# A change to a kernel

A Trainium2 kernel in Tile. Each change is traced through the code before it is run; then its result is given, and at the end why.

## The inputs

From the reference program:

~~~python
D_MODEL = 1024
BATCH = 1
SEQ = 128
DEPTH = 2
DEC_BATCH = 1
DEC_SEQ = 512
PAST_LEN = 256
GRID_W = 64
H_A = 4
DH_A = 64
W_A = H_A * 2 * DH_A
H_B = 8
P_B = 64
G_B = 2
N_B = 64
DI_B = H_B * P_B
CONV_K = 5
CONV_DIM = DI_B + 2 * G_B * N_B
SSD_CHUNK = 128
H_C = 8
DH_C = 64
W_C = H_C * DH_C
NA_KH = 8
NA_KW = 16
N_BRANCH = 3
ROPE_BASE = 10000.0
Q_BLOCK = 128
EPS = 1e-6
IN_SIZES = (W_A, W_A, W_A, W_A,
            DI_B, CONV_DIM, 2 * H_B,
            W_C, W_C, W_C, W_C,
            N_BRANCH * D_MODEL)
IN_COLS = sum(IN_SIZES)
kernel_name = 'hybrid_diffattn_ssd_natten_prefix_step'
_first_inputs = setup_inputs
_narrow_inputs = setup_inputs
~~~

## The kernel

This version passes the check below. Parts that the changes do not touch are left out, as marked.

~~~python
from contextlib import ExitStack
from itertools import chain
import math
import numpy as np
import concourse.bass as bass
import concourse.tile as tile
from concourse import mybir
F32 = mybir.dt.float32
F32R = mybir.dt.float32r
AF = mybir.ActivationFunctionType
ALU = mybir.AluOpType
AX = mybir.AxisListType
PSUM = bass.MemoryType.PSUM
DRAM = bass.MemoryType.DRAM
DEPTH = 2
NT = 640
EPS = 1e-6
NEG = -1e30
SWAP = [(i + 16) % 32 for i in range(32)]
CA_Q, CA_K, CA_V, CA_G = 0, 512, 1024, 1536
CB_Z, CB_X, CB_DT = 2048, 2560, 3328
CC_Q, CC_K, CC_V, CC_G = 3344, 3856, 4368, 4880
C_M = 5392
FEAT = [c + 128 * i for c, n in ((CB_X, 6), (CA_K, 4), (CA_Q, 4), (CA_G, 4), (CC_V, 4), (CC_K, 4), (CC_Q, 4), (CC_G, 4), (C_M, 24))
        for i in range(n)]
FEAT_AT = {c: i for i, c in enumerate(FEAT)}
L1 = (0,)
LA = ((), (1, 2), (3,), (4, 5, 6, 7))
L2 = ()
LC = ((0,), (1,), (2, 3), (4, 5, 6, 7))
MA = ((0,), (), (1,), (2, 3))
M_ID, M_TF, M_TB, M_LE, M_GE, M_ONE = range(6)
def host_layout(inp):
    f = np.float32
    a = {}
    A = np.ascontiguousarray
# ... lines 37 to 69 left out
    tab = np.full((DEPTH, 16, 8, 3, 4, 15, 8), NEG, f)
    first = [[-1, 0, 1, 2], [1, 2, 3, 4], [5, 6, 7, 8]]
    for v in range(3):
        i = [0, 1, 3][v]
        for c16 in range(16):
            col = 16 * i + c16
            s0 = min(max(col - 8, 0), 48)
            for kb in range(4):
                for kc in range(8):
                    k = 8 * first[v][kb] + kc
                    if s0 <= k < s0 + 16:
                        tab[:, c16, :, v, kb, :, kc] = rpb[:, :, :, k - col + 15]
# ... lines 82 to 86 left out
    for p in range(128):
        d = p % 64
        ang = ((pos // 64) if d < 32 else (pos % 64)).astype(f) * inv[d % 16]
        cos[p] = np.cos(ang)
        sin[p] = np.sin(ang) * (f(-1) if d % 32 < 16 else f(1))
    a["rope"] = np.stack([cos, sin], axis=1)
    r, c = np.arange(128)[:, None], np.arange(128)[None, :]
    a["masks"] = A(np.stack([r == c, r > c, r < c, r <= c, r >= c, r + c >= 0]).astype(f).transpose(1, 0, 2))
    return a
OUTS = {
    "y": (8, 128, NT),
    "nkd": (DEPTH, 4, 128, 128),
    "nvd": (DEPTH, 128, 512),
# ... lines 100 to 103 left out
class Net:
    def __init__(self, nc, tc, a, o, dump=None):
        self.nc, self.tc, self.a, self.o = nc, tc, a, o
        self.dump = dump or (lambda *_: None)
    def pool(self, name, bufs=1, side="right", space=None):
        kw = dict(name=name, bufs=bufs, reuse_waits="tile")
        if space is None:
            kw["side"] = side
        else:
            kw["space"] = space
        return self.tc.tile_pool(**kw)
    def dma(self, out, in_):
        self.nc.sync.dma_start(out=out, in_=in_)
    def weights(self, src, k, n):
        nc = self.nc
        view = lambda t: t[:, 0:k * n].rearrange("p (k n) -> p k n", k=k)
        raw = view(self.wraw.tile([128, 1056], F32, tag="raw", name="raw"))
        self.dma(raw, src)
        hi = view(self.whi.tile([128, 1056], F32R, tag="hi", name="hi"))
        lo = view(self.wlo.tile([128, 1056], F32R, tag="lo", name="lo"))
        nc.scalar.activation(hi, raw, AF.Copy)
        nc.vector.tensor_tensor(out=lo, in0=raw, in1=hi, op=ALU.subtract)
        next(self.side, None)
        return hi, lo
    def w_part(self, l, m, part):
        return self.weights(self.a["w_feat"][l, m, :, 4 * part:4 * part + 4], 4, 128)
    def w_in(self, l, c):
        return self.weights(self.a["w_feat"][l, FEAT_AT[c]], 8, 128)
    def bank(self):
        return self.mm.tile([128, 512], F32, tag="mm", name="mm")
    def feat(self, w, rhs, evac, m=0, halves=(0, 1), part=None):
        nc = self.nc
        if part is not None:
            rhs = rhs[4 * part:4 * part + 4]
        K = len(rhs)
        for half in halves:
            ps = self.bank()[:, 0:320]
            for k in range(K):
                wh, wl = (t[:, k, m * 128:(m + 1) * 128] for t in w)
                rh, rl = (t[:, half * 320:(half + 1) * 320] for t in rhs[k])
                for n, (s, r) in enumerate(((wh, rh), (wh, rl), (wl, rh))):
                    nc.tensor.matmul(ps, lhsT=s, rhs=r, start=(k == 0 and n == 0), stop=(k == K - 1 and n == 2))
            evac(half, ps)
    def tok(self, w, t, n):
        nc = self.nc
        ps = self.bank()[:, 0:n]
        for k in range(8):
            hi, lo = w[k // 4]
            th, tl = (x[:, t * 128:(t + 1) * 128] for x in self.h[k])
            wh, wl = hi[:, k % 4, 0:n], lo[:, k % 4, 0:n]
            for q, (s, r) in enumerate(((th, wh), (th, wl), (tl, wh))):
                nc.tensor.matmul(ps, lhsT=s, rhs=r, start=(k == 0 and q == 0), stop=(k == 7 and q == 2))
        return ps
    def rstd(self, pool, ps, scale, n, eps_scale=1.0):
        nc = self.nc
        v = pool.tile([128, n], F32, tag=f"rv{n}", name="rv")
        nc.vector.tensor_scalar(out=v, in0=ps, scalar1=scale, scalar2=EPS, op0=ALU.mult, op1=ALU.add)
        r = pool.tile([128, n], F32, tag=f"rs{n}", name="rs")
        nc.gpsimd.tensor_tensor(out=r, in0=v, in1=self.mhalf[:, 0:n], op=ALU.pow)
        return r
    def colsum(self, ps, sq, n0):
        for t in range(5):
            self.nc.tensor.matmul(ps[:, n0 + t:n0 + t + 1], lhsT=sq[:, t * 128:(t + 1) * 128], rhs=self.ones[:, 0:1],
                                  start=True, stop=True)
    def load(self, names):
        for k in names:
            self.sm[k] = self.const.tile(list(self.a[k].shape), F32, name=k)
            self.dma(self.sm[k], self.a[k])
    def load_first(self):
        nc, a, c = self.nc, self.a, self.const
        self.sm = {}
        self.load(["cc", "masks", "b_ada", "norm_g"])
        self.masks = self.sm["masks"]
        cc = self.sm["cc"]
        self.ident = self.masks[:, M_ID, :]
        self.ones = self.masks[:, M_ONE, :]
        self.mhalf = c.tile([128, 8], F32, name="mhalf")
        nc.vector.memset(self.mhalf, -0.5)
        self.sc = c.tile([128, 8, 32], F32, name="sc")
        nc.vector.memset(self.sc, 0.0)
        th = c.tile([128, 8, 2], F32, name="cth")
        nc.scalar.activation(th, cc, AF.Tanh, scale=0.5)
        nc.vector.tensor_scalar(out=th, in0=th, scalar1=0.5, scalar2=0.5, op0=ALU.mult, op1=ALU.add)
        nc.vector.tensor_tensor(out=self.sc[:, :, 0:2], in0=th, in1=cc, op=ALU.mult)
    def load_rest(self):
        nc, c = self.nc, self.const
        self.load(["conv_w", "conv_b", "dt_bias", "a_log", "d_skip", "lam", "subln", "ssd_g", "final_g", "rope"])
        self.rope = self.sm["rope"]
        self.trir = c.tile([128, 2, 128], F32R, name="trir")
        self.onesr = c.tile([10, 128], F32R, name="onesr")
        nc.vector.tensor_copy(self.onesr, self.ones[0:10, :])
        self.five = c.tile([10, 5], F32, name="five")
        nc.vector.tensor_tensor(out=self.five, in0=self.ident[0:10, 0:5], in1=self.ident[0:10, 5:10], op=ALU.add)
        nc.vector.tensor_copy(self.trir, self.masks[:, M_TF:M_TB + 1, :])
    def ada_part(self, src, bias, dst, raws, p, pp):
        nc = self.nc
        ps = pp.tile([128, 512], F32, tag="ada", name="ada")[:, 0:256]
        for k in range(8):
            raw = raws()
            self.dma(raw.rearrange("p (s n) -> p s n", s=src(k).shape[1]), src(k))
            for g in range(4):
                nc.tensor.matmul(ps[32 * g:32 * g + 32, :], lhsT=self.sc[:, k, :], rhs=raw[:, 256 * g:256 * g + 256],
                                 start=(k == 0), stop=(k == 7))
            yield
        sb = p.tile([128, 256], F32, tag="asb", name="asb", bufs=1)
        nc.scalar.activation(sb, ps, AF.Copy)
        pt = pp.tile([128, 512], F32, tag="ada", name="adat").rearrange("p (b n) -> p b n", b=4)
        for b in range(2):
            nc.tensor.transpose(pt[:, b, :], sb[:, b * 128:(b + 1) * 128], self.ident)
        nc.vector.tensor_tensor(out=dst.rearrange("p (g b) e -> p b g e", b=2),
                                in0=pt[:, 0:2, :].rearrange("p b (g c) -> p b g c", g=4)[:, :, :, 0:2],
                                in1=bias.rearrange("p (g b) -> p b g", b=2).unsqueeze(3).to_broadcast([128, 2, 4, 2]), op=ALU.add)
    def ada(self, l, out, raws, p, pp):
        nc = self.nc
        for c in range(2):
            t = self.const.tile([128, 2, 4, 2], F32, name=f"ss{l}{c}")
            bias = p.tile([128, 8], F32, tag="ab", name="ab", bufs=1)
            nc.vector.tensor_copy(bias.rearrange("p (s b) -> p s b", s=2),
                                  self.sm["b_ada"][:, l, 0:16].rearrange("p (s c b) -> p s c b", s=2, c=2)[:, :, c])
            yield from self.ada_part(
                lambda k: self.a["w_ada"][l, 0:2, k, :, 512 * c:512 * c + 512].rearrange("s p n -> p s n"), bias,
                t.rearrange("p s b e -> p (s b) e"), raws, p, pp)
            ng = self.sm["norm_g"][:, l, 4 * c:4 * c + 4].unsqueeze(2).to_broadcast([128, 4, 2])
            nc.vector.scalar_tensor_tensor(out=t[:, 1], in0=t[:, 1], scalar=1.0, in1=ng, op0=ALU.add, op1=ALU.mult)
            out.append(t)
    def ada_gate(self, l, out, raws, p, pp):
        g = self.const.tile([128, 8, 2], F32, name=f"gate{l}")
        yield from self.ada_part(lambda k: self.a["w_ada"][l, 2, k].rearrange("p (s n) -> p s n", s=2),
                                 self.sm["b_ada"][:, l, 16:24], g, raws, p, pp)
        self.nc.vector.tensor_scalar(out=g, in0=g, scalar1=0.5, scalar2=None, op0=ALU.mult)
        out.append(g)
    def rms_x(self, x, half, pool, pp):
        nc = self.nc
        h0 = half * 320
        h = slice(h0, h0 + 320)
        acc = pool.tile([128, 320], F32, tag="acc", name="acc", bufs=2)
        nc.scalar.activation(acc, x[0][:, h], AF.Square)
        for k in range(1, 8):
            sq = pool.tile([128, 320], F32, tag="sq", name="sq", bufs=2)
            nc.scalar.activation(sq, x[k][:, h], AF.Square)
            nc.vector.tensor_tensor(out=acc, in0=acc, in1=sq, op=ALU.add)
        at = (0, 128, 192)
        ps = pp.tile([128, 512], F32, tag="ms", name="ms", bufs=1)
        v = pool.tile([128, 3], F32, tag="v", name="v", bufs=2)
        r = pool.tile([128, 3], F32, tag="r", name="r", bufs=2)
        for i, c in enumerate(at):
            nc.tensor.matmul(ps[:, i:i + 1], lhsT=acc[:, c:c + 128], rhs=self.ones[:, 0:1], start=True, stop=True)
        nc.vector.tensor_scalar(out=v, in0=ps[:, 0:3], scalar1=1.0 / 1024, scalar2=EPS, op0=ALU.mult, op1=ALU.add)
        nc.gpsimd.tensor_tensor(out=r, in0=v, in1=self.mhalf[:, 0:3], op=ALU.pow)
        rb = pp.tile([128, 512], F32, tag="rb", name="rb", bufs=2)[:, 0:320]
        d = pool.tile([128, 320], F32, tag="d", name="d", bufs=2)
        for i, c in enumerate(at):
            own = slice(0, 128) if i < 2 else slice(64, 128)
            nc.vector.tensor_scalar(out=d[:, c + own.start:c + 128], in0=self.ident[:, own], scalar1=r[:, i:i + 1], scalar2=None,
                                    op0=ALU.mult)
        nc.tensor.matmul(rb, lhsT=self.ones, rhs=d, start=True, stop=True)
        return rb
    def norm(self, l, x, half, ss, p, pp):
        self.norm_part(l, x, half, ss, self.rms_x(x, half, p, pp), range(8), p)
    def norm_part(self, l, x, half, ss, rb, ks, p):
        nc = self.nc
        h = slice(half * 320, half * 320 + 320)
        for k in ks:
            t = p.tile([128, 320], F32, tag="t", name="t", bufs=4)
            hi, lo = (v[:, h] for v in self.h[k])
            for e, s in (((0, slice(0, 128)), (1, slice(128, 320))) if half == 0 else ((1, slice(0, 320)),)):
                shift, scale = (ss[k // 4][:, i, k % 4, e:e + 1] for i in range(2))
                nc.vector.scalar_tensor_tensor(out=t[:, s], in0=x[k][:, h][:, s], scalar=scale, in1=rb[:, s], op0=ALU.mult,
                                               op1=ALU.mult)
                nc.scalar.activation(hi[:, s], t[:, s], AF.Identity, bias=shift)
                nc.vector.scalar_tensor_tensor(out=lo[:, s], in0=t[:, s], scalar=shift, in1=hi[:, s], op0=ALU.add,
                                               op1=ALU.subtract)
    def gate_in(self, l, c, p):
        nc = self.nc
        th = p.tile([128, NT], F32, tag="gate", name="gate")
        def evac(half, ps):
            t = th[:, half * 320:half * 320 + 320]
            nc.scalar.activation(t, ps, AF.Tanh, scale=0.5)
            nc.vector.scalar_tensor_tensor(out=t, in0=t, scalar=1.0, in1=ps, op0=ALU.add, op1=ALU.mult)
        self.feat(self.w_in(l, c), self.h, evac)
        return th
    def put_y(self, m, y):
        nc = self.nc
        hi, lo = self.y[m]
        nc.scalar.activation(hi, y, AF.Copy)
        nc.vector.tensor_tensor(out=lo, in0=y, in1=hi, op=ALU.subtract)
    def diff_v(self, l, hp, p):
        nc, a, o = self.nc, self.a, self.o
        vh = p.tile([128, 6, 256], F32R, tag="vh", name="vh")
        vl = p.tile([128, 6, 256], F32R, tag="vl", name="vl")
        vx = p.tile([128, 256], F32, tag="vx", name="vx")
        vr = p.tile([128, 2, 256], F32, tag="vr", name="vr")
        self.dma(vr, a["cvd"][l, :, :, hp * 256:(hp + 1) * 256])
        nc.scalar.activation(vh[:, 4:6, :], vr, AF.Copy)
        nc.vector.tensor_tensor(out=vl[:, 4:6, :], in0=vr, in1=vh[:, 4:6, :], op=ALU.subtract)
        w = [self.weights(a["w_v"][l, hp, i], 4, 256) for i in range(2)]
        for t in range(5):
            ps = self.tok(w, t, 256)
            if t == 0:
                nc.scalar.activation(vx, ps, AF.Copy)
                self.dma(o["nvd"][l, :, hp * 256:(hp + 1) * 256], vx)
            else:
                nc.scalar.activation(vh[:, t - 1, :], ps, AF.Copy)
                nc.vector.tensor_tensor(out=vl[:, t - 1, :], in0=ps, in1=vh[:, t - 1, :], op=ALU.subtract)
        return vh, vl, vx
    def diff_prep(self, l, p, cp):
        nc = self.nc
        lam_init = 0.8 - 0.6 * math.exp(-0.3 * l)
        lm = p.tile([128, 8], F32, name="lm")
        lt = p.tile([128, 2, 64], F32, name="lt")
        lv = self.sm["lam"][:, l]
        nc.vector.tensor_tensor(out=lt, in0=lv[:, 0:2], in1=lv[:, 2:4], op=ALU.mult)
        nc.vector.tensor_reduce(out=lm[:, 0:2], in_=lt, axis=AX.X, op=ALU.add)
# ... lines 317 to 319 left out
        sg = cp.tile([128, 1], F32, tag="sg", name="sg")
        nc.vector.tensor_scalar(out=sg, in0=self.sm["subln"][:, l:l + 1], scalar1=0.5 * (1.0 - lam_init), scalar2=None,
                                op0=ALU.mult)
        return lm[:, 5:6], sg
    def lat_part(self, half):
        return (slice(128, 320), slice(0, 192)) if half == 0 else (slice(0, 320), slice(192, 512))
    def rope_in(self, l, c, out, ctx, p):
        nc = self.nc
        def evac(half, ps):
            s, d = self.lat_part(half)
            n = d.stop - d.start
            if half == 0:
                nc.scalar.activation(ctx, ps[:, 0:128], AF.Copy)
            sh = p.tile([128, 320], F32, tag="sh", name="sh", bufs=2)[:, 0:n]
            nc.vector.tensor_tensor(out=out[:, d], in0=ps[:, s], in1=self.rope[:, 0, d], op=ALU.mult)
            nc.vector.stream_shuffle(sh, ps[:, s], mask=SWAP)
            nc.gpsimd.tensor_tensor(out=sh, in0=sh, in1=self.rope[:, 1, d], op=ALU.mult)
            nc.vector.tensor_tensor(out=out[:, d], in0=out[:, d], in1=sh, op=ALU.add)
        self.feat(self.w_in(l, c), self.h, evac)
    def diff_kq(self, l, h, p):
        nc, a, o = self.nc, self.a, self.o
        half = (slice(0, 64), slice(64, 128))
        ks = [p.tile([128, 768], F32R, tag=f"ks{m}", name="ks", bufs=2) for m in range(2)]
        qh = [p.tile([128, 512], F32R, tag=f"qh{m}", name="qh", bufs=2) for m in range(2)]
        ql = [p.tile([128, 512], F32R, tag=f"ql{m}", name="ql", bufs=2) for m in range(2)]
        kx = p.tile([128, 128], F32, tag="kx", name="kx", bufs=2)
        qx = p.tile([128, 128], F32, tag="qx", name="qx", bufs=2)
        kr = p.tile([128, 768], F32, tag="kr", name="kr")
# ... lines 348 to 354 left out
        qr = p.tile([128, 512], F32, tag="qr", name="qr")
        self.rope_in(l, CA_Q + 128 * h, qr, qx, p)
        for m in range(2):
            qd = p.tile([128, 512], F32, tag="qd", name="qd", bufs=2)
# ... lines 359 to 363 left out
    def diff_attn(self, l, h, v, kq, nlam, p, cp, ps, pp, after_ctx):
# ... lines 365 to 369 left out
        of = cp.tile([128, NT], F32, tag="of", name="of", bufs=4)
        zz = cp.tile([128, 5, 2], F32, tag="zz", name="zz", bufs=2)
        def soft(s, n, t):
            st = p.tile([128, 4], F32, tag="st", name="st", bufs=3)
            e = [p.tile([128, 768], F32, tag=f"e{m}", name="e", bufs=1)[:, 0:n] for m in range(2)]
            nc.vector.tensor_reduce(out=st[:, 0:2], in_=s, axis=AX.X, op=ALU.max)
            nc.vector.tensor_scalar(out=st[:, 0:2], in0=st[:, 0:2], scalar1=-0.125, scalar2=None, op0=ALU.mult)
            for m in range(2):
                nc.scalar.activation(e[m], s[:, m], AF.Exp, bias=st[:, m:m + 1], scale=0.125, accum_out=zz[:, t, m:m + 1])
            nc.vector.reciprocal(st[:, 2:3], zz[:, t, 1:2])
            nc.vector.tensor_scalar(out=st[:, 3:4], in0=st[:, 2:3], scalar1=zz[:, t, 0:1], scalar2=nlam, op0=ALU.mult,
                                    op1=ALU.mult)
            nc.vector.scalar_tensor_tensor(out=e[0], in0=e[1], scalar=st[:, 3:4], in1=e[0], op0=ALU.mult, op1=ALU.add)
            return e[0]
        def bank3():
            return ps.tile([128, 1536], F32, tag="s", name="s")
# ... lines 386 to 389 left out
        pt = pp.tile([128, 4, 128], F32, tag="t", name="t")
        nc.tensor.transpose(pt[:, 0, :], e, self.ident)
        px = p.tile([128, 128], F32, tag="px", name="px")
        nc.scalar.activation(px, pt[:, 0, :], AF.Copy)
        ov = pp.tile([128, 512], F32, tag="o", name="o")
# ... lines 395 to 397 left out
        for qp in range(2):
            ph = p.tile([128, 6, 256], F32R, tag="ph", name="ph")
            pl = p.tile([128, 6, 256], F32R, tag="pl", name="pl")
            for qi in range(2):
# ... lines 402 to 414 left out
                for b in range(2):
                    pt = pp.tile([128, 4, 128], F32, tag="t", name="t")
# ... lines 417 to 422 left out
            ov = pp.tile([128, 512], F32, tag="o", name="o")
# ... lines 424 to 430 left out
    def diff_norm(self, att, cp, pp):
        nc = self.nc
        of, zz = att
        sq = cp.tile([128, NT], F32, tag="diag", name="sq")
        nc.scalar.activation(sq, of, AF.Square)
        ov = pp.tile([128, 512], F32, tag="o", name="o")
        self.colsum(ov, sq, 0)
        rz = cp.tile([128, 5], F32, tag="rz", name="rz")
        nc.vector.reciprocal(rz, zz[:, :, 0])
        ms = cp.tile([128, 5], F32, tag="ms", name="ms")
# ... lines 441 to 444 left out
        rr = cp.tile([128, 2, 5], F32R, tag="rr", name="rr")
# ... lines 446 to 449 left out
        d = cp.tile([128, NT], F32R, tag="diag", name="rows")[0:10]
# ... lines 451 to 453 left out
    def diff_out(self, l, h, att, d, g, sg, pp):
        nc = self.nc
        of, zz = att
        for half in range(2):
            ps = pp.tile([128, 512], F32, tag="o", name="o")[:, 0:320]
            nc.tensor.matmul(ps, lhsT=self.onesr, rhs=d[:, half * 320:(half + 1) * 320], start=True, stop=True)
            t = of[:, half * 320:half * 320 + 320]
            nc.vector.scalar_tensor_tensor(out=t, in0=t, scalar=sg, in1=ps, op0=ALU.mult, op1=ALU.mult)
        nc.gpsimd.tensor_tensor(out=of, in0=of, in1=g, op=ALU.mult)
        self.dump(f"ya{l}_{h}", of)
        self.put_y(h, of)
    def ssd(self, l):
        nc, a, o, sm = self.nc, self.a, self.o, self.sm
        with ExitStack() as es:
            p = es.enter_context(self.pool("ssd"))
            pa = es.enter_context(self.pool("ps_a", space=PSUM))
            def bank(tag, bufs=1):
                return pa.tile([128, 512], F32, tag=tag, name=tag, bufs=bufs)
            cw = p.tile([128, 6, 5], F32, name="cw")
            cb = p.tile([128, 6], F32, name="cb")
            nc.vector.tensor_scalar(out=cw, in0=sm["conv_w"][:, l], scalar1=0.5, scalar2=None, op0=ALU.mult)
            nc.vector.tensor_scalar(out=cb, in0=sm["conv_b"][:, l], scalar1=0.5, scalar2=None, op0=ALU.mult)
            gz = p.tile([128, 4], F32, name="gz")
            nc.vector.tensor_scalar(out=gz, in0=sm["ssd_g"][:, l], scalar1=0.5, scalar2=None, op0=ALU.mult)
            ds = p.tile([128, 8], F32, name="ds")
            nc.vector.tensor_tensor(out=ds, in0=sm["d_skip"][:, l, 0:8], in1=sm["d_skip"][:, l, 8:16], op=ALU.add)
            xt = p.tile([128, 5, 512], F32, name="xt")
            bt = p.tile([128, 5, 128], F32, name="bt")
            bf = p.tile([128, NT], F32, name="bf")
            cf = p.tile([128, NT], F32, name="cf")
            sz = p.tile([128, 5, 512], F32, name="sz")
            dt = p.tile([128, 5, 16], F32, name="dt")
            with self.pool("conv") as q:
                pads = [None] * 4
                def xbc(m, half, w):
                    if half == 0:
                        pad = pads[m % 4] = self.stage.tile([128, 648], F32, tag=("th", "ac")[m % 2], name="pad")
# ... lines 491 to 493 left out
                    def evac_sum(half, ps):
                        t = self.pre[m]
                        for s, d in ((((0, 128), (2, 130)), ((128, 320), (134, 326))) if half == 0 else (((0, 320), (326, 646)),)):
                            nc.vector.tensor_tensor(out=pad[:, d[0]:d[1]], in0=ps[:, s[0]:s[1]],
                                                    in1=t[:, 320 * half + s[0]:320 * half + s[1]], op=ALU.add)
                    def evac(half, ps):
                        if half == 0:
                            nc.scalar.activation(pad[:, 2:130], ps[:, 0:128], AF.Copy)
                            nc.scalar.activation(pad[:, 134:326], ps[:, 128:320], AF.Copy)
                        else:
                            nc.scalar.activation(pad[:, 326:646], ps, AF.Copy)
# ... lines 505 to 512 left out
                for m in range(6):
# ... lines 514 to 520 left out
                    if m < 4:
                        v = q.tile([128, NT], F32, tag="v", name="v", bufs=2)
# ... lines 523 to 531 left out
                    th = q.tile([128, NT], F32, tag="cth", name="cth", bufs=2)
# ... lines 533 to 555 left out
            ab = p.tile([128, 5, 16], F32, name="ab")
            nc.vector.scalar_tensor_tensor(out=ab, in0=dt, scalar=-1.0, in1=dt, op0=ALU.mult, op1=ALU.max)
            nc.scalar.activation(ab, ab, AF.Exp, scale=-1.0)
            sr = p.tile([128, 5, 16], F32, name="sr")
# ... lines 560 to 562 left out
            s2 = p.tile([128, 5, 16], F32, name="s2")
# ... lines 564 to 571 left out
            aa = p.tile([128, 16], F32, name="aa")
            nc.scalar.activation(aa, sm["a_log"][:, l], AF.Exp)
            la = p.tile([128, 5, 16], F32, name="la")
            nc.vector.scalar_tensor_tensor(out=la, in0=dt, scalar=-1.0, in1=aa.unsqueeze(1).to_broadcast([128, 5, 16]),
                                           op0=ALU.mult, op1=ALU.mult)
            lh = p.tile([128, 5, 16], F32R, name="lh")
            ll = p.tile([128, 5, 16], F32R, name="ll")
# ... lines 579 to 585 left out
            ex = p.tile([128, 6, 5, 8], F32, name="ex")
            nc.scalar.activation(ex.rearrange("p a b c -> p (a b c)"), dps[:, 0:240], AF.Exp)
            wd = p.tile([128, 2, 5, 8], F32, name="wd")
            for d in range(2):
                nc.vector.tensor_tensor(out=wd[:, d], in0=ex[:, d], in1=dt[:, :, d * 8:d * 8 + 8], op=ALU.mult)
            dd = p.tile([128, 2, 5, 4], F32, name="dd")
            nc.vector.tensor_copy(dd[0:64], ex[0:64, 4:6, :, 0:4])
            nc.vector.tensor_copy(dd[64:128], ex[64:128, 4:6, :, 4:8])
            hs = p.tile([128, 4, 2, 256], F32, name="hs")
            self.dma(hs[:, 0, 0, :], a["st"][l, :, 0, :])
            self.dma(hs[:, 3, 1, :], a["st"][l, :, 1, :])
            def states(c, d):
                xw = p.tile([128, 8, 64], F32, tag="xw", name="xw", bufs=2)
                nc.gpsimd.tensor_tensor(out=xw, in0=xt[:, c].rearrange("p (h e) -> p h e", h=8),
                                        in1=wd[:, d, c].unsqueeze(2).to_broadcast([128, 8, 64]), op=ALU.mult)
                s = bank("t")
                for g in range(2):
                    nc.tensor.matmul(s[64 * g:64 * g + 64, 0:256], lhsT=bt[:, c, 64 * g:64 * g + 64],
                                     rhs=xw[:, 4 * g:4 * g + 4].rearrange("p h e -> p (h e)"), start=True, stop=True)
                return s[:, 0:256]
            for d in range(2):
                s = states(0, d)
                so = p.tile([128, 256], F32, tag="so", name="so")
# ... lines 609 to 621 left out
            for c in range(5):
                tk = slice(c * 128, (c + 1) * 128)
                cps = pa.tile([128, 2, 512], F32, tag="w", name="w")
# ... lines 625 to 627 left out
                cbf = p.tile([128, 2, 128], F32, tag="cbf", name="cbf")
                cbb = p.tile([128, 2, 128], F32, tag="cbb", name="cbb")
# ... lines 630 to 634 left out
                for g in range(2):
                    sg = bank("g")
                    for d in range(2):
                        for i, src in enumerate((lh, ll)):
                            rh = p.tile([128, 4, 128], F32R, tag=f"rh{i}", name="rh", bufs=2)
# ... lines 640 to 648 left out
                    ee = p.tile([128, 4, 128], F32, tag="ee", name="ee", bufs=2)
                    nc.scalar.activation(ee.rearrange("p h n -> p (h n)"), sg, AF.Exp)
                    ma = p.tile([128, 4, 128], F32, tag="ma", name="ma", bufs=2)
# ... lines 652 to 661 left out
                ysb = p.tile([128, 512], F32, tag="ysb", name="ysb")
# ... lines 663 to 666 left out
                if c > 0:
                    yo = pa.tile([128, 2, 512], F32, tag="w", name="w")
# ... lines 669 to 671 left out
                    for d in range(2):
                        ty = p.tile([128, 2, 4, 64], F32, tag="ty", name="ty")
# ... lines 674 to 679 left out
                st = p.tile([128, 1], F32, tag="yst", name="yst", bufs=2)
                sq = p.tile([128, 512], F32, tag="ty", name="ysq")
# ... lines 682 to 687 left out
                yf = p.tile([128, 4, 128], F32, tag="yf", name="yf")
# ... lines 689 to 695 left out
    def na_vkq(self, l, hp, p, pp, after_v=lambda: None):
        nc, a, o = self.nc, self.a, self.o
        half = (slice(0, 64), slice(64, 128))
        bias = p.tile([128, 2, 3, 256], F32, tag="bias", name="bias", bufs=2)
# ... lines 700 to 702 left out
        def rows(x):
            return slice(0, 3) if x == 0 else slice(3, 8)
        def by_block(dst, ps, x, scale=1.0):
            s, _ = self.lat_part(x)
            src = ps[:, s].rearrange("p (r b c) -> p b r c", b=8, c=8)
            d = dst.rearrange("p (b r c) -> p b r c", r=8, c=8)
            nc.scalar.activation(d[:, 1:8, rows(x)], src[:, 0:7], AF.Copy, scale=scale)
            nc.scalar.activation(d[:, 0, rows(x)], src[:, 7], AF.Copy, scale=scale)
        vx = p.tile([128, 128], F32, tag="vx", name="vx")
        vf = p.tile([128, 512], F32, tag="vf", name="vf")
        def evac_v(x, ps):
            if x == 0:
                nc.scalar.activation(vx, ps[:, 0:128], AF.Copy)
            by_block(vf, ps, x)
# ... lines 717 to 719 left out
        vs = p.tile([128, 6, 2, 2, 64], F32R, tag="vs", name="vs", bufs=2)
        vr = p.tile([128, 2, 2, 64], F32, tag="vr", name="vr")
# ... lines 722 to 724 left out
        pt = pp.tile([128, 4, 2, 64], F32, tag="t", name="t")
# ... lines 726 to 729 left out
        pt = pp.tile([128, 4, 128], F32, tag="t", name="t")
        nc.tensor.transpose(pt[:, 0, :], vx, self.ident)
        vt = p.tile([128, 128], F32, tag="vt", name="vt")
        nc.scalar.activation(vt, pt[:, 0, :], AF.Copy)
        kx = p.tile([128, 128], F32, tag="kx", name="kx")
        kf = p.tile([128, 768], F32, tag="kf", name="kf")
        self.dma(kf[:, 512:768], a["ckn"][l, hp])
        def evac_k(x, ps):
            if x == 0:
                nc.scalar.activation(kx, ps[:, 0:128], AF.Copy)
            by_block(kf[:, 0:512], ps, x)
        self.feat(self.w_in(l, CC_K + 128 * hp), self.h, evac_k)
        self.dma(o["nkn"][l, hp], kx)
        ks = [p.tile([128, 768], F32R, tag=f"ks{j}", name="ks") for j in range(2)]
# ... lines 744 to 747 left out
        qx = p.tile([128, 128], F32, tag="qx", name="qx")
        qf = p.tile([128, 512], F32, tag="qf", name="qf")
        def evac_q(x, ps):
            if x == 0:
                nc.scalar.activation(qx, ps[:, 0:128], AF.Copy, scale=0.125)
            s, _ = self.lat_part(x)
            nc.scalar.activation(qf.rearrange("p (i r c) -> p i r c", i=4, r=8)[:, :, rows(x)],
                                 ps[:, s].rearrange("p (r i c) -> p i r c", i=4, c=16), AF.Copy, scale=0.125)
        self.feat(self.w_in(l, CC_Q + 128 * hp), self.h, evac_q)
        qh, ql = [], []
        for j in range(2):
            qd = p.tile([128, 512], F32, tag="qd", name="qd")
            self.dma(qd[half[0], :], qf[half[j], :])
            self.dma(qd[half[1], :], qf[half[j], :])
            qh.append(p.tile([128, 512], F32R, tag=f"qh{j}", name="qh"))
            ql.append(p.tile([128, 512], F32R, tag=f"ql{j}", name="ql"))
# ... lines 764 to 766 left out
    def na_ctx(self, vkq, y, p, ps, pp):
        nc = self.nc
        half = (slice(0, 64), slice(64, 128))
        bias, vs, vt, kx, ks, qx, qh, ql = vkq
        st = p.tile([128, 8], F32, tag="st", name="st", bufs=3)
        e = p.tile([128, 512], F32, tag="e", name="e", bufs=2)[:, 0:256].rearrange("p (j n) -> p j n", j=2)
        for j in range(2):
            s = ps.tile([128, 512], F32, tag="s", name="s", bufs=2)[:, 0:128]
# ... lines 775 to 780 left out
        pt = pp.tile([128, 4, 128], F32, tag="t", name="t")
        for j in range(2):
            nc.tensor.transpose(pt[:, j, :], e[:, j], self.ident)
        px = p.tile([128, 2, 128], F32, tag="px", name="px")
        nc.scalar.activation(px, pt[:, 0:2, :], AF.Copy)
        ov = pp.tile([128, 512], F32, tag="o", name="o")
# ... lines 787 to 789 left out
    def na_head(self, j, vkq, y, p, ps, pp):
        nc = self.nc
        half = (slice(0, 64), slice(64, 128))
        bias, vs, vt, kx, ks, qx, qh, ql = vkq
        ph = p.tile([128, 4, 4, 128], F32R, tag="ph", name="ph")
        pl = p.tile([128, 4, 4, 128], F32R, tag="pl", name="pl")
        for i in range(4):
            s = ps.tile([128, 512], F32, tag="s", name="s", bufs=2)
# ... lines 798 to 802 left out
            st = p.tile([128, 8], F32, tag="st", name="st", bufs=3)
            e = p.tile([128, 512], F32, tag="e", name="e", bufs=2)
            nc.vector.tensor_tensor_reduce(out=e[:, 0:256], in0=s[:, 0:256], in1=bias[:, j, (0, 1, 1, 2)[i], :],
                                           scale=1.0, scalar=-3e38, op0=ALU.add, op1=ALU.max, accum_out=st[:, 0:1])
            nc.vector.tensor_reduce(out=st[:, 1:2], in_=s[:, 256:512], axis=AX.X, op=ALU.max)
            nc.vector.tensor_scalar(out=st[:, 2:3], in0=st[:, 0:1], scalar1=st[:, 1:2], scalar2=-1.0, op0=ALU.max,
                                    op1=ALU.mult)
            nc.scalar.activation(e[:, 0:256], e[:, 0:256], AF.Exp, bias=st[:, 2:3], accum_out=st[:, 3:4])
            nc.scalar.activation(e[:, 256:512], s[:, 256:512], AF.Exp, bias=st[:, 2:3], accum_out=st[:, 4:5])
            nc.vector.tensor_tensor(out=st[:, 5:6], in0=st[:, 3:4], in1=st[:, 4:5], op=ALU.add)
            nc.vector.reciprocal(st[:, 6:7], st[:, 5:6])
            nc.vector.tensor_scalar(out=e, in0=e, scalar1=st[:, 6:7], scalar2=None, op0=ALU.mult)
            pt = pp.tile([128, 4, 128], F32, tag="t", name="t")
# ... lines 816 to 819 left out
        ov = pp.tile([128, 512], F32, tag="o", name="o")
        def pv(t, out, sel, first=False, last=False):
            lw = vs[:, t, j].rearrange("p x e -> p (x e)")
            for x, q in enumerate((ph, pl)):
                nc.tensor.matmul(out, lhsT=lw, rhs=sel(q), start=(first and x == 0), stop=(last and x == 1))
        pv(4, ov, lambda q: q[:, :, 2, :], first=True)
        pv(5, ov, lambda q: q[:, :, 3, :])
        for t in (1, 2, 3):
            flat = lambda q: q.rearrange("p i s n -> p (i s) n")
            pv(t, ov[:, (t - 1) * 128:(t + 1) * 128], lambda q: flat(q)[:, 4 * t - 3:4 * t + 1:3, :])
        pv(0, ov[:, 0:128], lambda q: q[:, 0, 0, :])
        pv(0, ov[:, 384:512], lambda q: q[:, 3, 1, :], last=True)
        t2 = p.tile([64, 512], F32, tag="t2", name="t2")
        nc.scalar.activation(t2, ov[64:128, :], AF.Copy)
        tiles = lambda v: v.rearrange("p (i r c) -> p i r c", i=4, r=8)
        nc.vector.tensor_tensor(out=y[half[j], 128:640].rearrange("p (r i c) -> p i r c", r=8, i=4), in0=tiles(ov[0:64, :]),
                                in1=tiles(t2), op=ALU.add)
    def na_out(self, l, hp, y, g):
        self.nc.vector.scalar_tensor_tensor(out=y, in0=y, scalar=0.5, in1=g, op0=ALU.mult, op1=ALU.mult)
        self.dump(f"yc{l}_{hp}", y)
    def logit(self, l, b, m):
        nc = self.nc
        th = self.stage.tile([128, NT], F32, tag="th", name="th")
        def evac(half, ps):
            nc.scalar.activation(th[:, half * 320:half * 320 + 320], ps, AF.Tanh, scale=0.5)
        self.feat(self.w_in(l, C_M + 1024 * b + 128 * m), self.h, evac)
        return th
    def merge(self, l, b, m, wb, accd, first=False, mg=None, thd=None, more=None):
        nc = self.nc
        stage = more if more is not None and m > 1 else self.stage
        if thd is None:
            th = self.logit(l, b, m)
        else:
            th = stage.tile([128, NT], F32, tag="th", name="th")
            self.dma(th, thd[m])
        if not first:
            ac = stage.tile([128, NT], F32, tag="ac", name="ac")
            self.dma(ac, accd[m])
        def evac(half, ps):
            s = slice(half * 320, half * 320 + 320)
            nc.vector.scalar_tensor_tensor(out=th[:, s], in0=th[:, s], scalar=1.0, in1=ps, op0=ALU.add, op1=ALU.mult)
        self.feat(wb, self.y, evac, m % 2)
        if not first:
            nc.vector.tensor_tensor(out=th, in0=th, in1=ac, op=ALU.add)
        if mg is None:
            self.dma(accd[m], th)
        else:
            self.dump(f"mg{l}_{m}", th)
            hi, lo = mg[m]
            nc.scalar.activation(hi, th, AF.Copy)
            nc.vector.tensor_tensor(out=lo, in0=th, in1=hi, op=ALU.subtract)
    def logits(self, l, b, ms):
        for m in ms:
            self.dma(self.thd[b, m], self.logit(l, b, m))
    def merges(self, l, b, mps, accd, spilled=(), **kw):
        for mp in mps:
            wb = self.weights(self.a["w_br"][l, b, mp], 4, 256)
            for j in range(2):
                m = 2 * mp + j
                self.merge(l, b, m, wb, accd, thd=self.thd[b] if m in spilled else None, **kw)
    def out_proj(self, l, mg, x, gate, half):
        nc, a = self.nc, self.a
        for m in range(8):
            def evac(_, ps):
                for e, s, d in (((0, slice(0, 128), slice(0, 128)), (1, slice(128, 320), slice(128, 320))) if half == 0
                                else ((1, slice(0, 320), slice(320, 640)),)):
                    nc.vector.scalar_tensor_tensor(out=x[m][:, d], in0=ps[:, s], scalar=gate[:, m, e:e + 1], in1=x[m][:, d],
                                                   op0=ALU.mult, op1=ALU.add)
            self.feat(self.weights(a["w_out"][l, m], 8, 128), mg, evac, halves=(half,))
    def build(self):
        nc, tc, a, o = self.nc, self.tc, self.a, self.o
        with ExitStack() as es:
            E = es.enter_context
            self.const = E(self.pool("const", side="left"))
            self.wraw = E(self.pool("wraw", bufs=2, side="left"))
            self.whi = E(self.pool("whi", bufs=3, side="left"))
            self.wlo = E(self.pool("wlo", bufs=3, side="left"))
            hpool = E(self.pool("h", side="left"))
            ypool = E(self.pool("y", side="left"))
            self.stage = E(self.pool("stage", bufs=2, side="left"))
            self.mm = E(self.pool("mm", bufs=3, space=PSUM))
            dram = E(tc.tile_pool(name="dram", bufs=1, space=DRAM))
            self.h = [tuple(hpool.tile([128, NT], F32R, name=f"h{s}{k}") for s in "hl") for k in range(8)]
            self.y = [tuple(ypool.tile([128, NT], F32R, name=f"y{s}{k}") for s in "hl") for k in range(4)]
            xd = dram.tile([8, 128, NT], F32, name="xd")
            accd = dram.tile([8, 128, NT], F32, name="accd")
            self.thd = dram.tile([3, 8, 128, NT], F32, name="thd")
            src = a["x"]
            self.side = iter(())
            self.load_first()
            self.pre = None
            self.pre_end = ExitStack()
            pre = self.pre_end.enter_context(self.pool("pre", side="left"))
            with self.pool("x0") as xp, self.pool("aw0", bufs=9) as wp, self.pool("ps_a0", space=PSUM) as pp:
                x = [xp.tile([128, NT], F32, name=f"x{k}") for k in range(8)]
                def load_x(half):
                    for k in range(8):
                        self.dma(x[k][:, half * 320:half * 320 + 320], src[k][:, half * 320:half * 320 + 320])
                load_x(0)
                nxt = []
                ada = self.ada(0, nxt, lambda: wp.tile([128, 1024], F32, tag="aw", name="aw"), wp, pp)
                for _ in range(8):
                    next(ada)
                w = [self.w_part(0, m, 0) for m in range(2)]
                load_x(1)
                for _ in ada:
                    pass
                with self.pool("norm") as np_:
                    rb = [self.rms_x(x, half, np_, pp) for half in range(2)]
                    for half in range(2):
                        self.norm_part(0, x, half, nxt, rb[half], range(4), np_)
                    self.pre = []
                    for m in range(6):
                        t = pre.tile([128, NT], F32, name=f"pre{m}")
                        self.pre.append(t)
                        self.feat(w[m] if m < 2 else self.w_part(0, m, 0), self.h,
                                  lambda half, ps: nc.scalar.activation(t[:, half * 320:half * 320 + 320], ps, AF.Copy), part=0)
                        if m == 1:
                            for half in range(2):
                                self.norm_part(0, x, half, nxt, rb[half], range(4, 8), np_)
                self.load_rest()
            for l in range(DEPTH):
                with ExitStack() as ph:
                    with self.pool("dv") as vp:
                        self.ssd(l)
                        cp = ph.enter_context(self.pool("carry", side="left"))
                        pp = ph.enter_context(self.pool("ps_c", space=PSUM))
                        v = self.diff_v(l, 0, vp)
                        self.logits(l, 1, range(8))
                        self.logits(l, 0, L1)
                        with self.pool("diff") as p, self.pool("ps_d", space=PSUM) as ps:
                            nlam, sg = self.diff_prep(l, p, cp)
                            kq = self.diff_kq(l, 0, p)
                            pend = []
                            for h in range(4):
                                att = self.diff_attn(l, h, v, kq, nlam, p, cp, ps, pp, lambda: pend and pend.pop()())
                                if h < 3:
                                    kq = self.diff_kq(l, h + 1, p)
                                if h == 0:
                                    self.merges(l, 1, range(4), accd, first=True, spilled=range(8))
                                g = self.gate_in(l, CA_G + 128 * h, cp)
                                self.logits(l, 0, LA[h])
                                if h == 1:
                                    v = self.diff_v(l, 1, vp)
                                d = self.diff_norm(att, cp, pp)
                                pend.append(lambda h=h, att=att, d=d, g=g: self.diff_out(l, h, att, d, g, sg, pp))
                    self.logits(l, 2, L2)
                    with self.pool("na") as p, self.pool("ps_n", space=PSUM) as ps:
                        vkq = self.na_vkq(l, 0, p, pp, lambda: pend and pend.pop()())
                        ys, gate, nxt = [], [], []
                        raws = lambda: self.wraw.tile([128, 1056], F32, tag="raw", name="raw")[:, 0:1024]
                        self.side = chain(self.ada_gate(l, gate, raws, p, ps),
                                          self.ada(l + 1, nxt, raws, p, ps) if l + 1 < DEPTH else ())
                        for hp in range(4):
                            y = cp.tile([128, NT], F32, tag="of", name="y", bufs=4)
                            ys.append(y)
                            self.na_ctx(vkq, y, p, ps, pp)
                            for j in range(2):
                                self.na_head(j, vkq, y, p, ps, pp)
                            if hp < 3:
                                vkq = self.na_vkq(l, hp + 1, p, pp)
                            self.merges(l, 0, MA[hp], accd, spilled=range(8))
                            g = self.gate_in(l, CC_G + 128 * hp, cp)
                            self.logits(l, 2, LC[hp])
                            self.na_out(l, hp, y, g)
                        for hp in range(4):
                            self.put_y(hp, ys[hp])
                        for _ in self.side:
                            pass
                with self.pool("tail") as tp, self.pool("more", bufs=3) as more, self.pool("ps_x", space=PSUM) as pp:
                    mg = [tuple(tp.tile([128, NT], F32R, name=f"mg{s}{k}") for s in "hl") for k in range(8)]
                    self.merges(l, 2, range(4), accd, mg=mg, spilled=range(8), more=more)
                    with self.pool("x") as xp, self.pool("norm") as np_:
                        x = [xp.tile([128, NT], F32, name=f"x{k}") for k in range(8)]
                        for k in range(8):
                            self.dma(x[k], src[k])
                        for half in range(2):
                            h = slice(half * 320, half * 320 + 320)
                            self.out_proj(l, mg, x, gate[0], half)
                            if l + 1 < DEPTH:
                                for k in range(8):
                                    self.dma(xd[k][:, h], x[k][:, h])
                                self.norm(l + 1, x, half, nxt, np_, pp)
                            else:
                                rb = self.rms_x(x, half, np_, pp)
                                for k in range(8):
                                    nc.vector.scalar_tensor_tensor(out=x[k][:, h], in0=x[k][:, h],
                                                                   scalar=self.sm["final_g"][:, k:k + 1], in1=rb,
                                                                   op0=ALU.mult, op1=ALU.mult)
                                    self.dma(o["y"][k][:, h], x[k][:, h])
                        src = xd
def host_outputs(r):
    y = r["y"].reshape(1024, NT).T
    A = np.ascontiguousarray
    nkd = r["nkd"].transpose(0, 3, 1, 2)[None]
    nvd = r["nvd"].reshape(DEPTH, 128, 4, 128)[None]
    nkn = r["nkn"].transpose(0, 3, 1, 2).reshape(1, DEPTH, 128, 8, 64)
    nvn = r["nvn"].transpose(0, 3, 1, 2).reshape(1, DEPTH, 128, 8, 64)
    nst = r["nst"].reshape(DEPTH, 2, 64, 2, 4, 64).transpose(0, 3, 1, 4, 5, 2).reshape(1, DEPTH, 2, 8, 64, 64)
    return tuple(A(v) for v in (y[None, 0:128], y[None, 128:640], nkd, nvd, nkn, nvn, nst))
def kernel(**inputs):
    import concourse.bacc as bacc
    from concourse.bass_utils import run_bass_kernel_spmd
    arrays = host_layout({k: np.asarray(v) for k, v in inputs.items()})
    nc = bacc.Bacc("TRN2", target_bir_lowering=False, num_devices=1)
    a = {k: nc.dram_tensor("in_" + k, v.shape, mybir.dt.from_np(v.dtype), kind="ExternalInput").ap() for k, v in arrays.items()}
    o = {k: nc.dram_tensor("out_" + k, s, F32, kind="ExternalOutput").ap() for k, s in OUTS.items()}
    with tile.TileContext(nc, schedule_with_timeline_sim=True) as tc:
        Net(nc, tc, a, o).build()
    r = run_bass_kernel_spmd(nc, [{"in_" + k: v for k, v in arrays.items()}], core_ids=[0])
    return host_outputs({k: r.results[0]["out_" + k] for k in OUTS})
~~~

## The check

Each version is built for the chip and then run in the instruction-level simulator with its race detector on. The run must end, and the outputs must be finite and agree with the reference within bounds. A version can fail by a data race, a semaphore race, a deadlock, NaN or inf, wrong values, a read of memory that it has not written, or a refusal by the build. The simulator fills memory that was never written with NaN and refuses most reads of bytes that still belong to an earlier tile. Tile gives a tile its slot at its first write; tiles of one tag take their slots in the order in which the code first writes them, while other ready work may be reordered; a deadlock over slots is found when the kernel is built.

## Change 1, to the kernel above

~~~diff
--- before.py
+++ after.py
@@ -169,7 +169,7 @@
         for k in names:
             self.sm[k] = self.const.tile(list(self.a[k].shape), F32, name=k)
             self.dma(self.sm[k], self.a[k])
-    def load_first(self):
+    def load_first(self, p):
         nc, a, c = self.nc, self.a, self.const
         self.sm = {}
         self.load(["cc", "masks", "b_ada", "norm_g"])
@@ -179,12 +179,14 @@
         self.ones = self.masks[:, M_ONE, :]
         self.mhalf = c.tile([128, 8], F32, name="mhalf")
         nc.vector.memset(self.mhalf, -0.5)
-        self.sc = c.tile([128, 8, 32], F32, name="sc")
+        self.sc = p.tile([128, 8, 32], F32, name="sc")
         nc.vector.memset(self.sc, 0.0)
         th = c.tile([128, 8, 2], F32, name="cth")
         nc.scalar.activation(th, cc, AF.Tanh, scale=0.5)
         nc.vector.tensor_scalar(out=th, in0=th, scalar1=0.5, scalar2=0.5, op0=ALU.mult, op1=ALU.add)
         nc.vector.tensor_tensor(out=self.sc[:, :, 0:2], in0=th, in1=cc, op=ALU.mult)
+        self.sv = c.tile([128, 8, 2], F32, name="sv")
+        nc.vector.tensor_copy(self.sv, self.sc[:, :, 0:2])
     def load_rest(self):
         nc, c = self.nc, self.const
         self.load(["conv_w", "conv_b", "dt_bias", "a_log", "d_skip", "lam", "subln", "ssd_g", "final_g", "rope"])
@@ -226,10 +228,42 @@
             ng = self.sm["norm_g"][:, l, 4 * c:4 * c + 4].unsqueeze(2).to_broadcast([128, 4, 2])
             nc.vector.scalar_tensor_tensor(out=t[:, 1], in0=t[:, 1], scalar=1.0, in1=ng, op0=ALU.add, op1=ALU.mult)
             out.append(t)
-    def ada_gate(self, l, out, raws, p, pp):
+    def ada_cols(self, l, s, c, dst, bias, p, pp, tp):
+        nc = self.nc
+        acc = p.tile([128, 2, 512], F32, tag="acc", name="acc")
+        for q in range(4):
+            raw = self.wraw.tile([128, 1056], F32, tag="raw", name="raw")[:, 0:1024].rearrange("p (k n) -> p k n", k=2)
+            self.dma(raw, self.a["w_ada"][l, s, 2 * q:2 * q + 2, :, 512 * c:512 * c + 512].rearrange("k p n -> p k n"))
+            for i in range(2):
+                k = 2 * q + i
+                first = k == 0
+                m0 = acc[:, 0] if first else tp.tile([128, NT], F32, tag="diag", name="prod")[:, 0:512]
+                m1 = acc[:, 1] if first else raw[:, i]
+                nc.gpsimd.tensor_scalar(out=m0, in0=raw[:, i], scalar1=self.sv[:, k, 0:1], scalar2=None, op0=ALU.mult)
+                nc.scalar.activation(m1, raw[:, i], AF.Copy, scale=self.sv[:, k, 1:2])
+                if not first:
+                    for e, m in enumerate((m0, m1)):
+                        nc.gpsimd.tensor_tensor(out=acc[:, e], in0=acc[:, e], in1=m, op=ALU.add)
+            yield
+        ps = pp.tile([128, 512], F32, tag="ada", name="ada")[:, 0:8]
+        for t in range(4):
+            for e in range(2):
+                nc.tensor.matmul(ps[:, 2 * t + e:2 * t + e + 1], lhsT=acc[:, e, t * 128:(t + 1) * 128], rhs=self.ones[:, 0:1],
+                                 start=True, stop=True)
+        nc.vector.tensor_tensor(out=dst, in0=ps.rearrange("p (t e) -> p t e", e=2),
+                                in1=bias.unsqueeze(2).to_broadcast([128, 4, 2]), op=ALU.add)
+    def ada_later(self, l, out, p, pp, tp):
+        for c in range(2):
+            t = self.const.tile([128, 2, 4, 2], F32, name=f"ss{l}{c}")
+            for s in range(2):
+                yield from self.ada_cols(l, s, c, t[:, s], self.sm["b_ada"][:, l, 8 * s + 4 * c:8 * s + 4 * c + 4], p, pp, tp)
+            ng = self.sm["norm_g"][:, l, 4 * c:4 * c + 4].unsqueeze(2).to_broadcast([128, 4, 2])
+            self.nc.vector.scalar_tensor_tensor(out=t[:, 1], in0=t[:, 1], scalar=1.0, in1=ng, op0=ALU.add, op1=ALU.mult)
+            out.append(t)
+    def ada_gate(self, l, out, p, pp, tp):
         g = self.const.tile([128, 8, 2], F32, name=f"gate{l}")
-        yield from self.ada_part(lambda k: self.a["w_ada"][l, 2, k].rearrange("p (s n) -> p s n", s=2),
-                                 self.sm["b_ada"][:, l, 16:24], g, raws, p, pp)
+        for c in range(2):
+            yield from self.ada_cols(l, 2, c, g[:, 4 * c:4 * c + 4], self.sm["b_ada"][:, l, 16 + 4 * c:20 + 4 * c], p, pp, tp)
         self.nc.vector.tensor_scalar(out=g, in0=g, scalar1=0.5, scalar2=None, op0=ALU.mult)
         out.append(g)
     def rms_x(self, x, half, pool, pp):
@@ -906,11 +940,11 @@
             self.thd = dram.tile([3, 8, 128, NT], F32, name="thd")
             src = a["x"]
             self.side = iter(())
-            self.load_first()
             self.pre = None
             self.pre_end = ExitStack()
             pre = self.pre_end.enter_context(self.pool("pre", side="left"))
             with self.pool("x0") as xp, self.pool("aw0", bufs=9) as wp, self.pool("ps_a0", space=PSUM) as pp:
+                self.load_first(xp)
                 x = [xp.tile([128, NT], F32, name=f"x{k}") for k in range(8)]
                 def load_x(half):
                     for k in range(8):
@@ -967,9 +1001,8 @@
                     with self.pool("na") as p, self.pool("ps_n", space=PSUM) as ps:
                         vkq = self.na_vkq(l, 0, p, pp, lambda: pend and pend.pop()())
                         ys, gate, nxt = [], [], []
-                        raws = lambda: self.wraw.tile([128, 1056], F32, tag="raw", name="raw")[:, 0:1024]
-                        self.side = chain(self.ada_gate(l, gate, raws, p, ps),
-                                          self.ada(l + 1, nxt, raws, p, ps) if l + 1 < DEPTH else ())
+                        self.side = chain(self.ada_gate(l, gate, p, ps, cp),
+                                          self.ada_later(l + 1, nxt, p, ps, cp) if l + 1 < DEPTH else ())
                         for hp in range(4):
                             y = cp.tile([128, NT], F32, tag="of", name="y", bufs=4)
                             ys.append(y)
~~~

### Trace

1. The hunks, in the diff's order.
 - `load_first(self, p)`: new parameter.
 - `self.sc` ([128,8,32] fp32, 1024 B per partition) moves from `const` to pool `p`. New const tile `sv` [128,8,2] (64 B) is a copy of `sc[:, :, 0:2]`.
 - `ada_cols` is new: tag `acc` [128,2,512] in `na`, tag `raw` in `wraw`, tag `diag` in carry, PSUM tag `ada` in `ps_n`.
 - `ada_later` is new: const tiles `ss{l}{c}`. `ada_gate` now calls `ada_cols` twice.
 - `build`: `load_first(xp)` is called inside the x0 block, `raws` goes, and `self.side` chains the new generators with `cp` as `tp`.

2. Lifetime of `sc`. Does anything read it after x0 closes? Besides the copy into `sv`, the only printed reader is `ada_part`, `lhsT=self.sc[:, k, :]`. `ada_part` is now called only by `ada`, and the only call of `ada` is `self.ada(0, ...)`, drained by `for _ in ada: pass` inside x0. Later layers read `self.sv`, which sits in `const` and is written by `nc.vector.tensor_copy(self.sv, self.sc[:, :, 0:2])` after the product into `sc`. `load_first(xp)` precedes `rms_x` and `norm_part`, so `ones`, `ident`, `mhalf` and `masks` exist before use. Opening `pre` before `load_first` does not disturb `const`: `load_rest` already adds const tiles after `pre` opens.

3. Shapes of the load. The uses in `ada` and the old gate give `w_ada` axes [l, s, k, p, 1024]. The slice `[l, s, 2q:2q+2, :, 512c:512c+512]` is [2,128,512], rearranged to [128,2,512]. `raw[:, 0:1024]` with k=2 is [128,2,512]. For q=0 it holds k=0,1; for q=2, k=4,5; for q=3, k=6,7. All eight k are covered once, and every byte read was loaded.

4. The accumulation by hand.
 - k=0: `m0 = acc[:,0]`, written by GpSimd as raw times `sv[:,0,0:1]`; `m1 = acc[:,1]`, written by ScalarE with `scale=sv[:,0,1:2]`. Both halves are thus written before any add.
 - k=1: `m0` is a `diag` tile, `m1 = raw[:,1]` in place, then two adds into `acc`.
 - k=4 and k=7 follow the same form.
 
 Can the in-place ScalarE write destroy `raw[:,i]` before GpSimd has read it for `m0`? The GpSimd read is traced first, and Tile records the write-after-read on the same tile, so ScalarE waits. The following add reads `raw[:,i]` after the ScalarE write by a tracked read-after-write. All of it stays on the same partitions, and dependencies are tracked within GpSimd too.

5. Operand legality. GpSimd touches `raw`, `sv`, `diag` and `acc`, all SBUF. The Trainium skill's GPSIMD page bars only PSUM operands there, and none is one. The ScalarE scale is a [128,1] pointer, which its ScalarE page allows as a per-partition operand. The Copy function adds no pointer bias. VectorE reads `ps` as its single PSUM tensor input, with `bias` in SBUF.

6. PSUM. For t=0..3, e=0..1, each matmul writes column 2t+e of a [128,8] view: K=128, M=128, N=1, one group with start and stop. Does each `start=True` damage the columns already written? By the Trainium skill's PSUM page, `first_mm` clears bits and not data, and no column is accumulated again. All eight columns are written before the read. Banks during `na`: mm 3, ps_c `t` and `o` 2, `s` 2, `ada` 1, which is 8. The old `ada` tag used the same single bank.

7. Values. Output partition j of column 2t+e is the sum over k and p of `w[k,p,512c+128t+j] * sv[p,k,e]`, the old projection. The old `ada` bias index is 8s+4c+b; the new slice starts at 8s+4c. Old columns for g=0,1 land in s=0, blocks 0..3, and g=2,3 in s=1; `t[:, s]` is [128,4,2], the same layout. For the gate, c=0 fills blocks 0..3 with bias 16..19, c=1 fills blocks 4..7 with 20..23. The factor 0.5 and the `norm_g` step are kept. The order of fp32 additions changes only rounding.

8. The `diag` slot. Carry gives it one slot of 2560 B, used by `sq` and by `d` ("rows"). Does a `prod` overwrite the last head's `d` too early? `pend` holds `diff_out` for h=3, passed as `after_v` to `na_vkq(l, 0, ...)`; where it is called lies in left-out lines. `self.side` is replaced only after that call returns, so every `prod` is written after it. Successive `prod` tiles each end at their own GpSimd add, before the next is written.

9. Deadlock. `weights` takes `raw`, writes `hi` and `lo`, then calls `next(self.side, None)`. One step takes one `raw`, finishes all its uses, and yields holding only `acc`. There are two `raw` slots; each release needs only earlier instructions. The next `ada_cols` takes `acc` after the previous matmuls, which wait on the adds into their `acc` and on the `ada` bank, freed by the bias add. No edge points forward. The steps number 8 for the gate and 16 for the next layer, as before, and `for _ in self.side: pass` drains them before `na`, `ps_n` and carry close. `gate[0]` and `nxt` are therefore filled before the tail uses them.

10. SBUF in `na`, since the added tile is large.
 - Weights 8×4224 = 33792; h 40960; y 20480; stage 4×2592 = 10368.
 - Const, rounding small tiles to 32 B: about 12448, with `sc` gone and `sv` in.
 - Carry: `of` 10240, gate 2560, diag 2560 and small tiles, about 15712, taking two small unseen `rstd` tiles.
 - `na`: bias 12288, vs 12288, ph and pl 16384, the q operands 8192, ks 6144, e 4096, kf 3072, vf, qf, qd and t2 8192, vr and px 2048, vx, vt, kx and qx 2048, st 96: 74848. With `acc` 4096: 78944.
 
 The sum is 33792+40960+20480+10368+12448+15712+78944 = 212704 B. The Trainium skill's SBUF page gives about 208 KiB usable. It fits by about 100 B. The old `asb` and `ab` (1056 B) and the net 960 B from `sc` offset 2016 of the 4096. Some host shapes and carry lines are left out, so the margin carries real uncertainty, but no printed tile exceeds it.

11. SBUF in x0: `sc` adds 1024 there and const loses 960. Left side with `pre` 133408, xp 21504, aw0 37920, norm about 12928: 205760 B, which fits.

12. Weighing. Every traced access is ordered, initialised and legal, and the projection is algebraically the same. The riskiest new access is the `prod` write into `diag`, closed by `self.side = chain(...)` standing after `na_vkq(l, 0, ...)`. The remaining doubt is the tight space in `na`, where a refusal by the build would come first. The forecast is a pass.

Verdict before the run: it passes the check (chance of passing: 77 in 100).

### Result

The version passed the check. It also gave the right result on a Trainium2 chip.

## Why change 1 passed

A near version was refused by the build:

~~~text
ValueError: I-5897: Engine Pool is invalid for TensorScalarPtr instruction. Must be DVE. A scalar_tensor_tensor runs only on the Vector engine (DVE), and the compiler refuses the program. Use nc.vector.scalar_tensor_tensor
  line 131, in w_in: return self.weights(self.a["w_feat"][l, FEAT_AT[c]], 8, 128)
  line 126, in weights: next(self.side, None)
  line 264, in ada_gate: yield from self.ada_cols(l, 2, c, g[:, 4 * c:4 * c + 4], self.sm["b_ada"][:, l, 16 + 4 * c:20 + 4 * c], p, pp)
  line 243, in ada_cols: nc.gpsimd.scalar_tensor_tensor(out=acc[:, e], in0=raw[:, i], scalar=v, in1=acc[:, e], op0=ALU.mult,
~~~

From that version to this one (the hunks that bear on the fault; 2 others are left out):

~~~diff
--- before.py
+++ after.py
@@ -236,11 +236,13 @@
             self.dma(raw, self.a["w_ada"][l, s, 2 * q:2 * q + 2, :, 512 * c:512 * c + 512].rearrange("k p n -> p k n"))
             for i in range(2):
-                for e in range(2):
-                    v = self.sv[:, 2 * q + i, e:e + 1]
-                    if q + i == 0:
-                        nc.gpsimd.tensor_scalar(out=acc[:, e], in0=raw[:, i], scalar1=v, scalar2=None, op0=ALU.mult)
-                    else:
-                        nc.gpsimd.scalar_tensor_tensor(out=acc[:, e], in0=raw[:, i], scalar=v, in1=acc[:, e], op0=ALU.mult,
-                                                       op1=ALU.add)
+                k = 2 * q + i
+                first = k == 0
+                m0 = acc[:, 0] if first else tp.tile([128, NT], F32, tag="diag", name="prod")[:, 0:512]
+                m1 = acc[:, 1] if first else raw[:, i]
+                nc.gpsimd.tensor_scalar(out=m0, in0=raw[:, i], scalar1=self.sv[:, k, 0:1], scalar2=None, op0=ALU.mult)
+                nc.scalar.activation(m1, raw[:, i], AF.Copy, scale=self.sv[:, k, 1:2])
+                if not first:
+                    for e, m in enumerate((m0, m1)):
+                        nc.gpsimd.tensor_tensor(out=acc[:, e], in0=acc[:, e], in1=m, op=ALU.add)
             yield
         ps = pp.tile([128, 512], F32, tag="ada", name="ada")[:, 0:8]
@@ -1000,6 +1002,6 @@
                         vkq = self.na_vkq(l, 0, p, pp, lambda: pend and pend.pop()())
                         ys, gate, nxt = [], [], []
-                        self.side = chain(self.ada_gate(l, gate, p, ps),
-                                          self.ada_later(l + 1, nxt, p, ps) if l + 1 < DEPTH else ())
+                        self.side = chain(self.ada_gate(l, gate, p, ps, cp),
+                                          self.ada_later(l + 1, nxt, p, ps, cp) if l + 1 < DEPTH else ())
                         for hp in range(4):
                             y = cp.tile([128, NT], F32, tag="of", name="y", bufs=4)
~~~

The place where the change could most easily have broken is the multiply-and-accumulate in `ada_cols`. The near version did it in one Pool instruction, `nc.gpsimd.scalar_tensor_tensor(out=acc[:, e], ...)`. The build refused that with "Engine Pool is invalid for TensorScalarPtr instruction. Must be DVE", reached through `next(self.side, None)` in `weights`. The rule comes from the message: a `scalar_tensor_tensor` runs only on the Vector engine.

This version splits it. `nc.gpsimd.tensor_scalar(out=m0, ...)` forms one product, `nc.scalar.activation(m1, raw[:, i], AF.Copy, scale=self.sv[:, k, 1:2])` the other, and `nc.gpsimd.tensor_tensor(out=acc[:, e], in0=acc[:, e], in1=m, op=ALU.add)` adds. The near version already held the same `nc.gpsimd.tensor_scalar` form, and its message names only the fused form. The passing run shows that all three build.

The split needs room for a product. `m1` overwrites `raw[:, i]` after the Pool read, and `m0` borrows carry's `diag` slot. The last head's `d` in that slot is read by `diff_out`, which waits in `pend`; `self.side` is assigned only after `na_vkq(l, 0, ...)`, to which that call is handed. Where `na_vkq` calls it is left out; the pass shows that no live tile was taken. At k=0 both products land in `acc`, so nothing unwritten is added.

The trace in hindsight. Steps 4, 5, 7 and 8 carry the forecast, but step 5 closed Pool legality on PSUM alone: "The Trainium skill's GPSIMD page bars only PSUM operands there". The message shows a second bar, on the instruction: `scalar_tensor_tensor` is refused on Pool. The changed code uses only `tensor_scalar` and `tensor_tensor` there, so the conclusion stands.

Step 9's counts, 8 gate and 16 later, recount correctly: 2×4 and 4×4 yields.

Step 8 rested on the left-out call in `na_vkq`. Step 10's total of 212704 B adds up, but took unseen carry and host shapes, so the margin of about 100 B is a guess; the pass settles only that the tiles fit.

To carry over. When arithmetic moves to the Pool engine, check each instruction kind as well as its operands: the message refuses `scalar_tensor_tensor` there, while a separate multiply and add built. Then check whose slot the extra product takes and who still reads it.
